# A change to a kernel

A Trainium2 kernel in raw Bass. Each change is traced through the code before it is run; then its result is given, and at the end why.

## The inputs

From the reference program:

~~~python
D_MODEL = 1024
BATCH = 1
SEQ = 1024
DEPTH = 2
CHUNK = 64
N_EVEN = (DEPTH + 1) // 2
N_ODD = DEPTH // 2
RMS_EPS = 1e-6
L2_EPS = 1e-6
F32 = jnp.float32
BRANCH_WIDTH = D_MODEL // 2
MIX_WIDTH = 2 * BRANCH_WIDTH
GDN_HEAD_DIM = 128
GDN_HEADS = BRANCH_WIDTH // GDN_HEAD_DIM
GDN_CONV = 4
SWA_HEAD_DIM = 64
SWA_Q_HEADS = BRANCH_WIDTH // SWA_HEAD_DIM
SWA_KV_HEADS = SWA_Q_HEADS // 4
SWA_KV_WIDTH = SWA_KV_HEADS * SWA_HEAD_DIM
SWA_WINDOW = 128
SWA_WINDOW_CHUNKS = SWA_WINDOW // CHUNK
REL_BUCKETS = 32
REL_MAX_DIST = SWA_WINDOW
S5_GROUP = 16
S5_GROUPS = BRANCH_WIDTH // S5_GROUP
S5_STATE = 64
RWKV_HEAD_DIM = 64
RWKV_HEADS = BRANCH_WIDTH // RWKV_HEAD_DIM
RWKV_DECAY_LORA = 64
RWKV_A_LORA = 64
RWKV_GN_EPS = 64e-5
RWKV_SHIFT_WIDTH = 3 * BRANCH_WIDTH + RWKV_DECAY_LORA + RWKV_A_LORA
EVEN_SIZES = (3 * BRANCH_WIDTH, GDN_HEADS, GDN_HEADS, BRANCH_WIDTH, BRANCH_WIDTH, SWA_KV_WIDTH, SWA_KV_WIDTH, BRANCH_WIDTH)
EVEN_COLS = sum(EVEN_SIZES)
~~~

The reference program's inputs, by name, type and shape:

~~~text
x: float32 [1, 1024, 1024]
even_norm: float32 [1, 1024]
even_w_in: float32 [1, 1024, 3336]
gdn_conv_w: float32 [1, 4, 1536]
gdn_a_log: float32 [1, 4]
gdn_dt_bias: float32 [1, 4]
gdn_out_norm: float32 [1, 128]
swa_q_norm: float32 [1, 64]
swa_k_norm: float32 [1, 64]
swa_sinks: float32 [1, 8]
even_w_out: float32 [1, 1024, 1024]
rel_bias: float32 [32, 8]
odd_norm: float32 [1, 1024]
odd_w_in: float32 [1, 1024, 3200]
s5_lambda_re: float32 [1, 32, 64]
s5_lambda_im: float32 [1, 32, 64]
s5_log_step: float32 [1, 32]
s5_b_re: float32 [1, 32, 64, 16]
s5_b_im: float32 [1, 32, 64, 16]
s5_c_re: float32 [1, 32, 16, 64]
s5_c_im: float32 [1, 32, 16, 64]
s5_d: float32 [1, 512]
s5_w_glu: float32 [1, 512, 1024]
rwkv_mu: float32 [1, 1664]
rwkv_w0: float32 [1, 512]
rwkv_w2: float32 [1, 64, 512]
rwkv_a0: float32 [1, 512]
rwkv_a2: float32 [1, 64, 512]
rwkv_k_k: float32 [1, 512]
rwkv_k_a: float32 [1, 512]
rwkv_r_k: float32 [1, 8, 64]
rwkv_ln_w: float32 [1, 512]
rwkv_ln_b: float32 [1, 512]
odd_w_out: float32 [1, 1024, 1024]
~~~

## The kernel

This version passes the check below. Parts that the changes do not touch are left out, as marked.

~~~python
from contextlib import ExitStack
import math
import numpy as np
import concourse.bass as bass
from concourse import mybir
F32 = mybir.dt.float32
F32R = mybir.dt.float32r
I32 = mybir.dt.int32
ALU = mybir.AluOpType
ACT = mybir.ActivationFunctionType
AX = mybir.AxisListType.X
D, T, P = 1024, 1024, 128
KT = D // P
NT = T // P
# ... lines 15 to 48 left out
    half, exact = 16, 8
# ... lines 50 to 58 left out
    for at, n, scale, eps in ((0, 8, 1, 64 * RMS_EPS), (8, 2, 1 / 64, RMS_EPS), (10, 4, 128, 128 * L2_EPS), (14, 4, 1, L2_EPS)):
# ... lines 60 to 78 left out
        self.ps = ctx.enter_context(nc.psum_tensor("banks", [P, 8, 512], F32))
    def sem(self, name, kept=False):
# ... lines 81 to 103 left out
    def at(self, col, shape, rows=(0, P)):
        n = int(np.prod(shape))
        (lo, area), = [(lo, area) for lo, hi, area in self.areas if lo <= col and col + n <= hi]
        v = area[rows[0]:rows[1], col - lo:col - lo + n]
        if len(shape) == 1:
            return v
        names = "abcd"[:len(shape)]
        return v.rearrange(f"p ({' '.join(names)}) -> p {' '.join(names)}", **{x: s for x, s in zip(names[1:], shape[1:])})
# ... lines 112 to 115 left out
A_BIG = 4224
A_F = [20608 + 4096 * i for i in range(7)]
A_T = 49280
GDN_INVERT = dict(blocks=A_F[3], lanes=A_F[3] + 1024, scratch=A_F[3] + 2048, corner=A_T + 3100)
R7_INVERT = [dict(blocks=blocks, scratch=A_F[6] + 1024, lanes=A_F[4] + 3072, corner=A_F[4] + 2048) for blocks in (A_F[6], A_F[4] + 1024)]
# ... lines 121 to 135 left out
def norm_transpose(co, tag, src, ahead, gained, gain=None, first=None, kept=None, stored=()):
# ... lines 137 to 148 left out
    summed, rooted, inverted, scaled, turned, gained_x, high, low_pool, low_dve, one_hot = (
        co.sem(f"{tag}_{x}") for x in ("summed", "rooted", "inverted", "scaled", "turned", "gained_x", "high", "low_pool", "low_dve", "one_hot"))
    sems = loaded + [summed, rooted, inverted, scaled, turned, gained_x, high, low_pool, low_dve, one_hot]
# ... lines 152 to 261 left out
    return dict(sync=sync, scalar=scalar, vector=vector, gpsimd=gpsimd, tensor=tensor, half_ready=half_ready, constants=constants, sems=sems)
def weight_slot(co, n):
    return co.at(A_F[5] + 1024 * (n % 3), (KT, P))
def project_ahead(co, tag, w, blocks, small=None):
    co.weights_in = [co.sem(f"{tag}_w{i}") for i in range(3)]
    co.small_in = co.sem(f"{tag}_small_in")
    co.w_split = [co.sem(f"{tag}_w_{x}") for x in ("high", "low")]
    co.projecting = co.weights_in + [co.small_in] + co.w_split
# ... lines 270 to 319 left out
def project(co, tag, w, blocks, conv_w=None, small=None, mu=None, also=None, beside=None, glu=None, norm=None):
# ... lines 321 to 336 left out
    high, low = co.w_split
# ... lines 338 to 361 left out
    banks = lambda b: co.ps[:, b:b + 2, :]
    co.u_spilled, co.finished, co.small_out = spilled, finished, small_out
    co.convolved = convolved
# ... lines 365 to 583 left out
def swa_norms(co, queries, key, gains, loads, later):
# ... lines 585 to 589 left out
    rows = co.at(A_T + 2048, (Q,))
    high, low = co.row_parts
    scale, eps = (co.at(A_CST + C_PARAM + i, (1,)) for i in range(2))
    pairs = co.pairs_r
    own_quarter = co.at(A_CST + C_QUARTER, (4,))
    quarters = [(slice(R * q, R * q + R), slice(Q * q, Q * q + Q)) for q in range(4)]
    paired, squared, summed, rooted, inverted, high_r, low_r, spread, normed, key_in, value_in, gates_in, other_in, expanded, q_squared, q_summed, q_kept = (co.sem(f"eq_{x}") for x in (
# ... lines 597 to 680 left out
    return dict(sync=sync, scalar=scalar, tensor=tensor, vector=vector, q_squared=(q_squared, HG), q_kept=(q_kept, 1), key_normed=(normed, 1), all_normed=(normed, N), value_in=(value_in, 16), gates_in=(gates_in, 16 * len(loads[2:])),
                expanded=(expanded, 1))
# ... lines 683 to 685 left out
    rows = slice(32 * b, 32 * b + 32)
    return nc.scalar.activation(dst[rows, first:first + 4, :], store[rows, first:first + 4, 32 * b:32 * b + 32], ACT.Copy)
def invert(co, tag, store, at, first_bank=0, four=False, pace=lambda t: t, paces={}, ready=None, free=None, second=37, zz_made=None):
# ... lines 689 to 696 left out
    half = [slice(0, 64), slice(64, 128)]
    bank = lambda rows, i, s: co.ps[rows, i, :].rearrange("p (m s) -> p m s", s=s)
    pair = [(first_bank + 2 * h * four, first_bank + 2 * h * four + 1) for h in range(2)]
    of_group = lambda g: first_bank + g % (4 if four else 2)
    cleared, chain, x_ready, v_ready, zeroed, x_placed, v_placed, y_made, y_out, z_made, x10_out, z_out, yy_made, yy_out, zz_out = (
        co.sem(f"{tag}_{x}") for x in ("cleared", "chain", "x_ready", "v_ready", "zeroed", "x_placed", "v_placed", "y_made", "y_out", "z_made",
                                       "x10_out", "z_out", "yy_made", "yy_out", "zz_out"))
    zz_made = zz_made or co.sem(f"{tag}_zz_made")
# ... lines 705 to 853 left out
    return dict(gpsimd=gpsimd, vector=vector, scalar=scalar, tensor=tensor, finished=finished, made=((zz_made, 4), (zz_out, 4)))
# ... lines 855 to 874 left out
def gdn_front(co, a_log, dt_bias):
# ... lines 876 to 891 left out
    rows = co.at(A_F[3] + 3072, (Q,))
    high, low = (co.rounded(f"k_rows_{n}", A_F[3] + 1024 * i, (T,)) for i, n in enumerate(("hi", "lo")))
# ... lines 894 to 896 left out
    n_st = co.at(A_F[4], (N, P))
    blocks = co.at(GDN_INVERT["blocks"], (N, 32))
    decay, scored = ([co.at(A_F[3] + 1024 + 1024 * i + 512 * c, (HG, P)) for c in range(2)] for i in range(2))
    strict = co.at(A_CST + C_UT0 + P, (P,)).rearrange("p (o t) -> p o t", o=1).to_broadcast([P, HG, P])
    ident, upper = co.at(A_CST + C_ID, (P,)), co.at(A_CST + C_UT0, (P,))
    bank = lambda b: co.ps[:, b, :].rearrange("p (h t) -> p h t", h=HG)
    loaded, on_act, on_dve, on_pe, squared, summed, rooted, inverted, high_r, low_r, spread, normed, cumulated, products, decayed, n_made, clipped, sliced, rowed, headed, dch = (
        co.sem(f"gdf_{x}") for x in ("loaded", "on_act", "on_dve", "on_pe", "squared", "summed", "rooted", "inverted", "high_r", "low_r", "spread", "normed",
                                     "cumulated", "products", "decayed", "n_made", "clipped", "sliced", "rowed", "headed", "dch"))
    co.n_sliced, co.n_made = sliced, n_made
# ... lines 907 to 910 left out
    def scalar(act):
# ... lines 912 to 916 left out
        def slices(c):
# ... lines 918 to 1031 left out
        for i, rows_ in enumerate((comb_rows, co.gc_rows)):
# ... lines 1033 to 1053 left out
    return dict(sync=sync, scalar=scalar, tensor=tensor, vector=vector)
def gdn_state(co, expanded, q_squared):
# ... lines 1056 to 1059 left out
    n_st = co.at(A_F[4], (NT * HG, P))
    G = A_BIG + 2112
    qk_at, kt_at, bv_at = ([co.at(G + 1536 * i + 512 * j, (HG, P)) for i in range(2)] for j in range(3))
    decay, grow = ([co.at(G + 3072 + 1024 * j + 512 * i, (HG, P)) for i in range(2)] for j in range(2))
    VN, R, S = co.at(G + 5120, (HG, P)), co.at(A_BIG + 15552, (HG, P)), co.at(A_T + 3072, (HG, P))
    ident, upper = co.at(A_CST + C_ID, (P,)), co.at(A_CST + C_UT0, (P,))
    incl = upper.rearrange("p (o t) -> p o t", o=1).to_broadcast([P, HG, P])
    bank = lambda b: co.ps[:, b, :].rearrange("p (h t) -> p h t", h=HG)
# ... lines 1068 to 1071 left out
    zeroed, ks, resid, vn_made, vn_out, outs, o_out, updated = (
        co.sem(f"gds_{x}") for x in ("zeroed", "ks", "resid", "vn_made", "vn_out", "outs", "o_out", "updated"))
    pairs = lambda c: [(2 * c + pair, pair, (2 * pair, 2 * pair + 1)) for pair in range(2)]
# ... lines 1075 to 1201 left out
    return dict(gpsimd=gpsimd, tensor=tensor, vector=vector, scalar=scalar)
# ... lines 1203 to 1207 left out
    co.skew = nc.dram_tensor("bias_by_query", (heads, 64 * 192), F32, kind="Internal").ap()
# ... lines 1209 to 1233 left out
    return dict(sync=sync, tensor=tensor, vector=vector)
# ... lines 1235 to 1240 left out
def swa_attend(co, sinks, zb, ahead, norms, late):
# ... lines 1242 to 1247 left out
    C, NC = 2, T // 64
# ... lines 1249 to 1254 left out
    scored, added, maxed, inverted, powered, normed, turned, pt_out, mixed, gated, dch = (
        co.sem(f"swa_{x}") for x in ("scored", "added", "maxed", "inverted", "powered", "normed", "turned", "pt_out", "mixed", "gated", "dch"))
    banks = co.ps[:, 4:4 + C, :].rearrange("p c (h t) -> p (c h) t", h=WB)
# ... lines 1258 to 1396 left out
    return dict(sync=sync, gpsimd=gpsimd, tensor=tensor, vector=vector, scalar=scalar)
NORM_PACES = dict(scalar=(0, 0.5, 4, 7), tensor=(3, 8, 10, 11), vector=(1, 2, 5, 7))
FINISH_PACES = dict(scalar=(0, 0, 0.2, 2.7, 5, 7), tensor=(0.1, 0.11, 4.5, 7, 8, 9), vector=(0, 0, 0.7, 3, 6.6, 9.6))
def delta_norm(co, x, gain, gate):
# ... lines 1401 to 1404 left out
    high, low = (co.rounded(f"eo_rows_{n}", here + 2048 + 1024 * i, (T,)) for i, n in enumerate(("hi", "lo")))
    rows = co.at(here, (Q,))
    own_quarter = co.at(A_CST + C_QUARTER, (4,))
    quarters = [(slice(32 * q, 32 * q + 32), slice(Q * q, Q * q + Q)) for q in range(4)]
    squared, summed, joined, rooted, inverted, high_r, low_r, spread, gated = (
        co.sem(f"eo_{n}") for n in ("squared", "summed", "joined", "rooted", "inverted", "high_r", "low_r", "spread", "gated"))
    normed = co.sem("eo_normed")
# ... lines 1412 to 1417 left out
        nc.scalar.activation(rows, rows, ACT.Sqrt, bias=co.at(co.eps_at[HEAD * RMS_EPS * L2_EPS], (1,)), scale=1.0 / HEAD).then_inc(rooted, 1)
# ... lines 1419 to 1465 left out
    return dict(scalar=scalar, tensor=tensor, vector=vector), normed, (gated, N)
def project_out(co, tag, w, mixed, hi_at, lo_at, res, dst, stored, paces, ready, freed, w_at, rows, early, fetched=False, fetch={}, keep=None, split=(), slots=range(KT), after=None, begin=0, split_made=(), banks_free=None):
# ... lines 1468 to 1485 left out
    summed, squared, rooted, rated = (co.sem(f"{tag}_{x}") for x in ("summed", "squared", "rooted", "rated"))
# ... lines 1487 to 1586 left out
    return dict(sync=sync, scalar=scalar, tensor=tensor, vector=vector)
def start(co):
    nc = co.nc
    co.constants_in, co.identity_in, set_ = co.sem("constants"), co.sem("identity"), co.sem("epsilons")
    co.xt = [co.rounded(f"xt_{n}", A_BIG + 8192 * i, (KT, T)) for i, n in enumerate(("hi", "lo"))]
    co.w_parts = [[co.rounded(f"w_{n}{i}", A_F[5] + 3072 + 2048 * m + 1024 * i, (KT, P)) for i in range(2)] for m, n in enumerate(("hi", "lo"))]
    co.small_parts = co.rounded("wsmall_parts", A_EARLY, (KT, 16))
    co.chunk_r = co.rounded("one_chunk", A_MISC + 992, (NT,))
    co.gc_rows = co.rounded("gc_rows", A_MISC + 864, (P,))
    co.gc_by_head = co.rounded("gc_by_head", A_BIG + 7744, (HG, P))
    co.row_parts = [co.rounded(f"rows_{n}", A_T + 1024 * i, (T,)) for i, n in enumerate(("hi", "lo"))]
    co.row_parts_big = [co.rounded(f"rows_big_{n}", A_BIG + 1024 * i, (T,)) for i, n in enumerate(("hi", "lo"))]
    co.row_parts_out = [co.rounded(f"rows_out_{n}", A_F[6] + 1024 * i, (T,)) for i, n in enumerate(("hi", "lo"))]
    co.two_pairs_r = co.rounded("two_pairs", A_T + 3632, (2, P))
    co.hot_r = co.rounded("one_hot", A_MISC + 832, (32,))
    co.pairs_r = co.rounded("pairs", A_BIG + 13504, (5, P))
    co.q_squares = co.at(A_T + 3600, (T // 4,))
    co.eps_at = {RMS_EPS: A_MISC + 568, GN_EPS: A_MISC + 569, 128 * L2_EPS: A_MISC + 570, 64 * RMS_EPS: A_MISC + 571, HEAD * RMS_EPS * L2_EPS: A_MISC + 572}
# ... lines 1605 to 1609 left out
def even_layer(co, a, cst, x, dst, following):
# ... lines 1611 to 1617 left out
    zg = nc.dram_tensor("even_gates", (2 * WB, P, T), F32, kind="Internal").ap()
# ... lines 1619 to 1633 left out
    w_in = [co.sem(f"eout_w{k}", kept=True) for k in range(3)]
    w_ahead = [(co.at(A_F[3] + 1024 * k, (D,)), a["even_w_out"][0][W + k * P:W + (k + 1) * P, :], sem) for k, sem in enumerate(w_in)]
    cleared = clearing(co, at=-20)
    norms = swa_norms(co, qb, kb, (qn, kn), [(kb, kvb[0]), (vb, kvb[1])] + [(zb[b], zg[WB + b]) for b in range(WB)], [(za[b], zg[b]) for b in range(WB)])
    side_by_side(co, cleared, norms, swa_attend(co, a["swa_sinks"][0], co.at(A_F[6], (WB, T)), w_ahead, norms, 10), gdn_state(co, norms["expanded"], norms["q_squared"]))
    kept = [co.at(A_F[4 if t < 4 else 3] + 1024 * (t % 4), (D,)) for t in range(NT)]
    out_stored = [co.sem(f"eout_stored{i}", kept=True) for i in range(3)]
    cleared = clearing(co, at=100)
    normed, delta_normed, gated = delta_norm(co, v, on, za)
# ... lines 1643 to 1648 left out
    return dict(gained=gained, kept=kept, stored=[(out_stored[i], 16 * len(range(i, NT, 3))) for i in range(3)])
SG, SP, SCH, SC8 = 32, 64, 16, 8
NPAIR = SG // 2
# ... lines 1652 to 1673 left out
        half = [co.at(A_F[0] + 3840, (2, P)), co.at(A_F[4] + 3840, (2, P))]
        whole = co.at(A_EARLY, (4, P))
        self.before = [[whole[:, 0:2, :], whole[:, 2:4, :]], half]
# ... lines 1677 to 1695 left out
    co.s5_loaded, co.b_in, co.d_in = (co.sem(f"s5_{x}", kept=True) for x in ("loaded", "b_in", "d_in"))
# ... lines 1697 to 1710 left out
    co.c_in = co.sem("s5_c_in")
    return [(co.s5.cnat[i][:, :, d, :], a[f"s5_c_{name}"][0].rearrange("g c p -> (g c) p").rearrange("(n q) p -> q n p", q=P), co.c_in)
            for i, name in enumerate(("re", "im")) for d in range(2)]
def s5_beside(co, a, u5, y5, ahead):
# ... lines 1715 to 1720 left out
    co.r7_loads = 16 * len(ahead)
    (step_out, rates, grown, angles, turned_angles, c_turned, c_taken, bp_made, ck_made, bp_turned, bp_taken, zeroed, k_made, k_out, placed,
     fed, scanned, made, y_out, cubed, tanhed, gelu, high, low, dch, ahead_in) = (co.sem(f"s5_{x}") for x in (
         "step_out", "rates", "grown", "angles", "turned_angles", "c_turned", "c_taken", "bp_made", "ck_made", "bp_turned", "bp_taken",
         "zeroed", "k_made", "k_out", "placed", "fed", "scanned", "made", "y_out", "cubed", "tanhed", "gelu", "high", "low", "dch", "ahead_in"))
    gelu_in, u_in, y_stored = ([co.sem(f"s5_{x}{b}") for b in range(WB)] for x in ("gelu_in", "u_in", "y_stored"))
    co.r7_loaded = ahead_in
# ... lines 1728 to 1761 left out
    def scalar(act):
# ... lines 1763 to 1787 left out
        def store_y(b):
            us = s.us[b % 2].rearrange("p (m g) t -> p m g t", g=2)
            for g in range(2):
                act.wait_ge(made, 2 * b + g + 1)
                nc.scalar.activation(us[:, :, g, :], co.ps[:, 4 + g, :].rearrange("p (m t) -> p m t", m=4), ACT.Copy).then_inc(y_out, 1)
            act.wait_ge(y_out, 2 * b + 2)
# ... lines 1794 to 1798 left out
        def high_of(b):
            act.wait_ge(gelu, b + 1)
            nc.scalar.activation(s.y_high[b], s.y[b], ACT.Copy).then_inc(high, 1)
# ... lines 1802 to 1829 left out
    def tensor(pe):
# ... lines 1831 to 1843 left out
        def kernels(b):
# ... lines 1845 to 1849 left out
            if b >= 2:
                pe.wait_ge(y_out, 2 * (b - 1))
# ... lines 1852 to 1867 left out
        def outputs(b):
# ... lines 1869 to 1871 left out
            if b == WB - 1:
                pe.wait_ge(y_out, 2 * b)
# ... lines 1874 to 1877 left out
            for m in range(4):
                for i in range(2):
                    for g in range(2):
                        rows = slice(64 * g, 64 * g + 64)
                        last = nc.tensor.matmul(out(g, m), s.ck[i][rows, 4 * b + m, 1:9, :].rearrange("p k c -> p (k c)"), s.before[i][m // 2][rows, m % 2, :], start=False, stop=m == 3 and i == 1)
                        if m == 3 and i == 1:
                            last.then_inc(made, 1)
# ... lines 1885 to 1912 left out
    def vector(dve):
# ... lines 1914 to 1975 left out
        for at, powers in ((4, (1, 2, 4)), (5, (8, 16)), (6, (32,)), (7, (64,))):
# ... lines 1977 to 1981 left out
            for m in powers:
                pairs = NPAIR // 2 if m == 64 else NPAIR
# ... lines 1984 to 1989 left out
        def scan(b):
# ... lines 1991 to 2007 left out
            if b:
                dve.wait_ge(made, 2 * b)
# ... lines 2010 to 2029 left out
        def low_of(b):
            dve.wait_ge(high, b + 1)
            tt(s.y_low[b], s.y[b], s.y_high[b].bitcast(F32), ALU.subtract).then_inc(low, 1)
# ... lines 2033 to 2055 left out
    return dict(sync=sync, gpsimd=gpsimd, scalar=scalar, tensor=tensor, vector=vector), dict(x=(s.y_high, s.y_low), low=low)
LOGW = -math.exp(-0.5)
class R7:
    def __init__(self, co, half):
# ... lines 2060 to 2075 left out
        self.n_st = co.at(A_BIG + 4096 * half, (NT * 4, P))
        self.blocks = co.at(R7_INVERT[half]["blocks"], (NT * 4, 32))
# ... lines 2078 to 2088 left out
def clearing(co, at=-2, still=None, only=None):
# ... lines 2090 to 2095 left out
    return dict(gpsimd=gpsimd, old=old)
def reusing(co, cleared, at):
    nc = co.nc
    reusable = co.sem("reusable")
    old = cleared["old"]
    cleared["old"] = ()
    def gpsimd(pool):
        yield 4.5
        nc.gpsimd.memset(co.at(A_MISC + 584, (1,)), 0.0).then_inc(reusable, 1)
    def waiting(eng):
        yield at
        eng.wait_ge(reusable, 1)
    co.release(old)
    return dict(gpsimd=gpsimd, tensor=waiting, vector=waiting, scalar=waiting)
def beside_preparation(d):
    return dict(
        tensor=dict(gates=(0, 0), sums=8, bonus=(d + 6.5, d + 12.5), spread=d + 14.5, pairs=lambda c: d + 30 + c),
        scalar=dict(start=0, gates=(1, 8), root=9, decay=(d + 8, d + 14), high=d + 13, slices=lambda c: d + 31 + c),
        gpsimd=dict(shift=(d + 6, d + 12), rate=(d + 17, d + 19), zero=d + 26),
        vector=dict(start=0, scan=(d, d + 6), centre=(d + 2, d + 8), keys=(d + 4, d + 10), root=d + 12, low=d + 13.5, decay=(d + 15, d + 18.5), normal=(d + 16.5, d + 17.5),
                    second=(d + 22, d + 25), late=(d + 23.5, d + 26.5), kept=lambda c: d + 30.5 + c))
BESIDE_GLU = dict(
    tensor=dict(gates=(24.5, 25), sums=25.5, bonus=(25.5, 26), spread=26.5, pairs=lambda c: 29),
    scalar=dict(start=24, gates=(24.75, 25.5), root=25.75, decay=(25.75, 26.5), high=26, slices=lambda c: 29),
# ... lines 2120 to 2126 stand in the diff
    (started, halved, made, v_placed, tanhed, rated, mixed, kk_raw, squared, summed, rooted, inverted, high_r, low_r, spread, normed, paired, centred, shifted,
     e0_out, e2_out, e1_out, formed, bonus, bout, b_rated, used, zeroed, pairs_made, kept, sliced, dch) = (co.sem(f"r7p{half}_{y}") for y in (
         "started", "halved", "made", "v_placed", "tanhed", "rated", "mixed", "kk_raw", "squared", "summed", "rooted", "inverted", "high_r", "low_r", "spread", "normed",
         "paired", "centred", "shifted", "e0_out", "e2_out", "e1_out", "formed", "bonus", "bout", "b_rated", "used", "zeroed", "pairs_made",
         "kept", "sliced", "dch"))
    startm = co.at(A_CST + C_START, (T,))
# ... lines 2133 to 2138 stand in the diff
    high, low = x.row_parts
    pairs = co.two_pairs_r
    scale, eps = (co.at(A_CST + C_PARAM + 4 + i, (1,)) for i in range(2))
    own_quarter = co.at(A_CST + C_QUARTER, (4,))
    quarters = [(slice(32 * q, 32 * q + 32), slice(Q * q, Q * q + Q)) for q in range(4)]
    strict = co.at(A_CST + C_M4 + P, (P,)).bitcast(I32)
    def tensor(pe):
        at = paces["tensor"]
        for j in range(2):
            yield at["gates"][j]
# ... lines 2149 to 2156 left out
            for h in range(2):
                for part in range(2):
                    rows_ = slice(64 * part, 64 * part + 64)
                    last = nc.tensor.matmul(banks(2 * j + part)[:, h, :], x.w2a2[rows_, cols], x.wa[rows_, h * 512:(h + 1) * 512], start=True, stop=True)
                    if h:
                        last.then_inc(made, 1)
        yield at["sums"]
        pe.wait_ge(tanhed, 2 if half else 3)
        for j in range(2):
            pe.wait_ge(squared, j + 1)
            for own, of in quarters:
                last = nc.tensor.matmul(banks(sums_at)[own, 0, 0:Q], co.at(A_CST + C_SUM2 + 31 - 2 * j, (32,)), sq[j][:, of], start=j == 0, stop=j == 1)
            last.then_inc(summed, 1)
        for j in range(2):
            yield at["bonus"][j]
# ... lines 2172 to 2175 left out
            for h in range(2):
                last = nc.tensor.matmul(banks(bonus_at[j])[:, h, :], x.rk1[j], x.late[j][:, h * 512:(h + 1) * 512], start=True, stop=True)
            last.then_inc(bonus, 1)
        yield at["spread"]
        pe.wait_ge(paired, 1)
        pe.wait_ge(low_r, 4)
        for j in range(2):
            if not half or j:
                pe.wait_ge(bout, j if half else j + 1)
            for h in range(2):
                hs = slice(512 * h, 512 * h + 512)
                nc.tensor.matmul(banks(spread_at[j])[:, h, :], pairs[:, j, :], low[:, hs], start=True, stop=False)
                last = nc.tensor.matmul(banks(spread_at[j])[:, h, :], pairs[:, j, :], high[:, hs], start=False, stop=True)
            last.then_inc(spread, 1)
        for c in range(NT):
            yield at["pairs"](c)
# ... lines 2192 to 2206 stand in the diff
        yield at["start"]
        if half:
            nc.scalar.activation(x.v[:, 1, :], x.v3_made, ACT.Copy).then_inc(v_placed, 1)
        else:
            act.wait_ge(co.convolved, 7)
            act.wait_ge(co.r7_loaded, co.r7_loads)
            nc.scalar.activation(x.wa[0:64, :], x.wa[0:64, :], ACT.Tanh).then_inc(started, 1)
        for j in range(2):
            yield at["gates"][j]
            for part, (out, bias) in enumerate(((x.lw[j], "w0"), (x.b[:, j, :], "a0"))):
                act.wait_ge(made, 2 * j + part + 1)
# ... lines 2218 to 2223 left out
            nc.scalar.activation(x.late[j], x.b[:, j, :], ACT.Identity, bias=c_("omka", j), scale=c_("k_a", j)).then_inc(mixed, 1)
            nc.scalar.activation(x.kk[:, j, :], x.k[:, j, :], ACT.Copy, scale=c_("k_k", j)).then_inc(kk_raw, 1)
            nc.scalar.activation(sq[j], x.k[:, j, :], ACT.Square, scale=c_("k_k", j)).then_inc(squared, 1)
        yield at["root"]
        act.wait_ge(summed, 2)
        nc.scalar.activation(rows, banks(sums_at)[:, 0, 0:Q], ACT.Sqrt, bias=eps, scale=scale).then_inc(rooted, 1)
        for j in range(2):
            if j:
                yield at["high"]
                act.wait_ge(inverted, 1)
                for q, (_, of) in enumerate(quarters):
                    nc.scalar.activation(high[:, of], rows, ACT.Copy, scale=own_quarter[:, q:q + 1]).then_inc(high_r, 1)
            yield at["decay"][j]
# ... lines 2237 to 2242 left out
            nc.scalar.activation(x.late[j], x.late[j], ACT.Exp).then_inc(e2_out, 1)
        for c0, c1 in ((0, 3), (3, 6), (6, 8)):
            yield at["slices"](c1)
            act.wait_ge(kept, c1)
            for b in range(4):
                own = slice(32 * b, 32 * b + 32)
                nc.scalar.activation(x.blocks[own, 4 * c0:4 * c1, :], x.n_st[own, 4 * c0:4 * c1, 32 * b:32 * b + 32], ACT.Copy).then_inc(sliced, 1)
    def gpsimd(pool):
        at = paces["gpsimd"]
        for j in range(2):
            yield at["shift"][j]
            pool.wait_ge(centred, j + 1)
            pool.wait_ge(bonus, j + 1)
            nc.gpsimd.tensor_tensor(x.late[j], x.centred[j], x.lw[j], ALU.subtract).then_inc(shifted, 1)
        for j in range(2):
            yield at["rate"][j]
            pool.wait_ge(normed, j + 1)
            nc.gpsimd.tensor_tensor(x.b[:, j, :], x.b[:, j, :], x.kk[:, j, :], ALU.mult).then_inc(b_rated, 1)
        yield at["zero"]
        if half == 0:
            pool.wait_ge(spread, 2)
            pool.wait_ge(centred, 2)
            nc.gpsimd.memset(x.n_st, 0.0).then_inc(zeroed, 1)
        else:
            pool.wait_ge(used, 4)
            nc.gpsimd.memset(x.n_st, 0.0).then_inc(zeroed, 1)
            pool.wait_ge(used, 8)
            for ring in x.ring:
                nc.gpsimd.memset(ring, 0.0).then_inc(zeroed, 1)
    def vector(dve):
# ... lines 2273 to 2286 left out
        nc.vector.tensor_copy(pairs[:, 0:2, :].rearrange("p i (m c) -> p (i m) c", c=64), bc(co.at(A_CST + C_ROW, (4,)), 64)).then_inc(paired, 1)
        for j in range(2):
# ... lines 2289 to 2299 left out
            dve.wait_ge(squared, j + 1)
            dve.wait_ge(mixed, 2 * j + 2)
            link(tt(x.k[:, j, :], x.k[:, j, :], x.late[j], ALU.mult))
            tt(x.late[j], x.r[:, j, :], x.k[:, j, :], ALU.mult).then_inc(formed, 1)
        def bonus_of(j):
            dve.wait_ge(bonus, j + 1)
            if half and j:
                dve.wait_ge(v_placed, 1)
            tt(x.bon[:, j, :], wide(bonus_at[j]), x.v[:, j, :], ALU.mult).then_inc(bout, 1)
        def decayed(j):
            dve.wait_ge(e0_out, j + 1)
            tt(x.r[:, j, :], x.r[:, j, :], x.g[j], ALU.mult).then_inc(used, 1)
            dve.wait_ge(e1_out, j + 1)
            tt(x.k[:, j, :], x.k[:, j, :], x.centred[j], ALU.mult).then_inc(used, 1)
        def normal(j):
            dve.wait_ge(spread, j + 1)
            v = x.kk[:, j, :].rearrange("p (h t) -> p h t", h=2)
            tt(v, v, banks(spread_at[j]), ALU.mult).then_inc(normed, 1)
        yield at["root"]
# ... lines 2319 to 2321 left out
        yield at["low"]
        dve.wait_ge(inverted, 1)
        for q, (_, of) in enumerate(quarters):
            dve.wait_ge(high_r, q + 1)
            nc.vector.scalar_tensor_tensor(low[:, of], rows, own_quarter[:, q:q + 1], high[:, of].bitcast(F32), ALU.mult, ALU.subtract).then_inc(low_r, 1)
        bonus_of(1)
        yield at["decay"][0]
# ... lines 2329 to 2333 left out
        yield at["decay"][1]
        decayed(1)
        for j in range(2):
            yield at["second"][j]
            dve.wait_ge(b_rated, j + 1)
            dve.wait_ge(e2_out, j + 1)
            tt(x.b[:, j, :], x.b[:, j, :], x.centred[j], ALU.mult).then_inc(used, 1)
            yield at["late"][j]
            tt(x.kk[:, j, :], x.kk[:, j, :], x.late[j], ALU.mult).then_inc(used, 1)
        for c in range(NT):
            yield at["kept"](c)
            if c == 0:
                dve.wait_ge(zeroed, 1)
# ... lines 2347 to 2354 stand in the diff
    nc = co.nc
    half = x.half
    mask = co.at(A_CST + C_M4, (3, P)).bitcast(I32)
    ident = co.at(A_CST + C_ID, (P,))
    tok = [[co.at(A_T + 384 * (2 * j + i), (3, P)) for i in range(2)] for j in range(2)]
    R, SA = (co.at(A_T + 1536 + 256 * i, (2, P)) for i in range(2))
    S = co.at(A_T + 2048 + 256 * half, (2, P))
    zeroed, turned, tok_out, pairs_made, kept, rs, r_out, solved, sa_out, ys, y_out, grown, added, updated, squared = sems.values()
    N = NT * half
    G = (NT - 1) * half
# ... lines 2365 to 2368 left out
    def gpsimd(pool):
        yield base - 9
        pool.wait_ge(prepared["v_placed"], 1)
        nc.gpsimd.memset(S, 0.0).then_inc(zeroed, 1)
    def tensor(pe):
        def unread(bank):
            nc.tensor.matmul(co.ps[:, bank, :].rearrange("p (a b) -> p a b", b=32), co.hot_r[:, 0:1].to_broadcast([P, P]),
                             co.hot_r.rearrange("p (o b) -> p o b", o=1).to_broadcast([P, 16, 32]), start=True, stop=True)
        def turn(c, j):
# ... lines 2378 to 2384 stand in the diff
                nc.tensor.transpose(turns[:, i * P:(i + 1) * P], src[:, j, c * P:(c + 1) * P], ident)
            nc.tensor.matmul(turns[:, 2 * P:3 * P], x.v[:, j, c * P:(c + 1) * P], x.centring, start=True, stop=True).then_inc(turned, 1)
        def pairs(c, j):
            ct = slice(c * P, (c + 1) * P)
            if N or c or j:
                pe.wait_ge(kept, 4 * (N + c) + 2 * j)
            for i, (key, query) in enumerate(((x.b, x.r), (x.k, x.kk), (x.k, x.r))):
                for a, rows in enumerate(halves):
                    last = nc.tensor.matmul(scores(2 * j + a)[:, i * P:(i + 1) * P], key[rows, j, ct], query[rows, j, ct], start=True, stop=True)
                    if i == 2:
                        last.then_inc(pairs_made, 1)
# ... lines 2396 to 2401 left out
        pairs(0, 0)
# ... lines 2403 to 2405 left out
        pairs(0, 1)
        pe.wait_ge(zeroed, 1 + half)
        for c in range(NT):
# ... lines 2409 to 2412 left out
            pe.wait_ge(kept, 4 * (N + c) + 4)
# ... lines 2414 to 2429 left out
            if c == 0:
                for inverse in ready:
                    pe.wait_ge(*inverse)
# ... lines 2433 to 2440 left out
            if N or c:
                pe.wait_ge(y_out, N + c)
# ... lines 2443 to 2462 left out
    def vector(dve):
        def keep(c, j):
            if N + c >= 2:
                dve.wait_ge(ys, N + c - 1)
            elif c + j == 0:
                dve.wait_ge(prepared["zeroed"], 3)
            for h in (2 * j, 2 * j + 1):
                dve.wait_ge(pairs_made, 4 * (N + c) + h + 1)
                nc.vector.copy_predicated(x.ring[c % 2][:, h, :, :], mask, scores(h).rearrange("p (s t) -> p s t", s=3)).then_inc(kept, 1)
# ... lines 2472 to 2495 left out
    def scalar(act):
# ... lines 2497 to 2505 left out
        for c in range(NT):
# ... lines 2507 to 2525 left out
            nc.scalar.activation(x.ysq[:, :, c * P:(c + 1) * P], out, ACT.Square).then_inc(squared, 1)
            nc.scalar.activation(x.kk[:, :, c * P:(c + 1) * P], out, ACT.Copy).then_inc(y_out, 1)
    return dict(gpsimd=gpsimd, tensor=tensor, vector=vector, scalar=scalar)
def gates_of(co, gates, base, free, gates_in):
    def sync(sp):
        yield base
        sp.wait_ge(*free)
        for half in range(2):
            x = R7(co, half)
            for j in range(2):
                sp.dma_start(x.zd[:, j, :], gates[WB + x.b0 + j]).then_inc(gates_in, 16)
        sp.wait_ge(gates_in, 16 * 4)
    co.gates_in = gates_in
    return dict(sync=sync)
def r7_finish(co, x, gated, first_bank, pace, after=None):
# ... lines 2541 to 2543 left out
    high, low = x.finish_rows
    pairs = co.two_pairs_r
    own_quarter = co.at(A_CST + C_QUARTER, (4,))
    quarters = [(slice(32 * q, 32 * q + 32), slice(Q * q, Q * q + Q)) for q in range(4)]
    summed, rooted, inverted, high_r, low_r, spread, scaled, done, dch = (co.sem(f"r7n{half}_{y_}") for y_ in ("summed", "rooted", "inverted", "high_r", "low_r", "spread", "scaled", "done", "dch"))
# ... lines 2549 to 2551 left out
    def tensor(pe):
        yield pace(0)
        if after is not None:
            pe.wait_ge(*after)
# ... lines 2556 to 2559 left out
        for j in range(2):
# ... lines 2561 to 2568 left out
            last.then_inc(spread, 1)
    def scalar(act):
# ... lines 2571 to 2575 left out
        for q, (_, of) in enumerate(quarters):
            nc.scalar.activation(high[:, of], rows, ACT.Copy, scale=own_quarter[:, q:q + 1]).then_inc(high_r, 1)
    def vector(dve):
# ... lines 2579 to 2584 left out
        for q, (_, of) in enumerate(quarters):
            dve.wait_ge(high_r, q + 1)
            nc.vector.scalar_tensor_tensor(low[:, of], rows, own_quarter[:, q:q + 1], high[:, of].bitcast(F32), ALU.mult, ALU.subtract).then_inc(low_r, 1)
        for j in range(2):
            y = x.kk[:, j, :]
            yield pace(5 + 3 * j)
            dve.wait_ge(spread, j + 1)
# ... lines 2592 to 2601 left out
def split_ahead(co, w, rows, mixed, mh, ml, wr, loads, loaded, base, fetched):
    nc = co.nc
    wh, wl = co.xt
    done, summed = co.finish_done, co.finish_summed
    high_m, low_m, high_w, low_w = (co.sem(f"oa_{x}") for x in ("high_m", "low_m", "high_w", "low_w"))
    N = len(mixed)
    def sync(sp):
        yield base + 1
        sp.wait_ge(summed, 1)
        for k, sem in enumerate(loaded):
            sp.dma_start(wr[k], w[rows[k]:rows[k] + P, :]).then_inc(sem, 16)
        for dst, src in loads:
            sp.dma_start(dst, src).then_inc(fetched, 16)
        sp.wait_ge(fetched, 16 * len(loads))
    def scalar(act):
        for k in range(N):
            yield base + 72.5 + 3 * k
            act.wait_ge(done, k + 1)
            nc.scalar.activation(mh[k], mixed[k], ACT.Copy).then_inc(high_m, 1)
            yield base + 74.5 + 3 * k
            act.wait_ge(loaded[k], 16)
            nc.scalar.activation(wh[:, k, :], wr[k], ACT.Copy).then_inc(high_w, 1)
    def vector(dve):
        for k in range(N):
            yield base + 73.2 + 3 * k
            dve.wait_ge(high_m, k + 1)
            nc.vector.tensor_tensor(ml[k], mixed[k], mh[k].bitcast(F32), ALU.subtract).then_inc(low_m, 1)
            yield base + 75 + 3 * k
            dve.wait_ge(high_w, k + 1)
            nc.vector.tensor_tensor(wl[:, k, :], wr[k], wh[:, k, :].bitcast(F32), ALU.subtract).then_inc(low_w, 1)
    return dict(sync=sync, scalar=scalar, vector=vector, made=(low_m, low_w), fetched=(fetched, 16 * len(loads)))
# ... lines 2633 to 2636 left out
def odd_layer(co, a, x, dst, tiles):
# ... lines 2638 to 2640 left out
    zg = nc.dram_tensor("odd_gates", (2 * WB, P, T), F32, kind="Internal").ap()
    oc = nc.dram_tensor("s5_out", (WB, P, T), F32, kind="Internal").ap()
# ... lines 2643 to 2645 left out
    blocks += [(at("zc", b), "turned_gate", zg[b]) for b in range(WB)] + [(at("zd", b), "gate", zg[WB + b]) for b in range(WB)]
    blocks += [(at("r", b), "shift", r[b]) for b in range(WB)] + [(ODD["wa"], "shift", co.at(A_F[4], (T,)))]
    first, second = R7(co, 0), R7(co, 1)
    blocks += [(at("k", b), "shift", k[b]) for b in range(WB)] + [(at("v", b), "shift", (v[:3] + [second.v3_made])[b]) for b in range(WB)]
    blocks += [(P * b, "glu", oc[b]) for b in range(WB)]
    cleared = clearing(co, at=2.5, still=co.projecting + [tiles["gained"]])
    norm = norm_transpose(co, "on", x, s5_ahead(co, a), **tiles)
    co.taken.extend(sem for sem, _ in tiles["stored"])
    norm_cleared = clearing(co, at=6, only=norm["sems"] + [sem for sem, _ in tiles["stored"]])
    s5, gelu = s5_beside(co, a, u5, y5, r7_ahead(co, a))
    project(co, "op", a["odd_w_in"][0], blocks, mu=a["rwkv_mu"][0], norm=norm, beside=together(s5, r7_prepare(co, first, BESIDE_GLU), cleared, norm_cleared),
            glu=dict(w=a["s5_w_glu"][0], gate=zg, x=gelu["x"], low=gelu["low"]))
    co.release(cleared["old"] + norm_cleared["old"])
    w_out = a["odd_w_out"][0]
    rows = [W, W + P, 0, P, 2 * P, 3 * P, W + 2 * P, W + 3 * P]
    s5_out = [co.at(A_F[4] + 3072, (T,)), co.at(A_BIG + 14336, (T,)), co.at(A_BIG + 15360, (T,)), zc[3]]
    mixed = r[:2] + s5_out + r[2:]
    high_at = [A_F[2] + 1024 * k for k in range(KT)]
    low_at = [A_F[1], A_F[1] + 1024] + [A_F[0] + 1024 * k for k in range(4)] + [A_F[1] + 2048, A_F[1] + 3072]
# ... lines 2665 to 2686 stand in the diff
          "rwkv_a2", "rwkv_k_k", "rwkv_k_a", "rwkv_r_k", "rwkv_ln_w", "rwkv_ln_b", "odd_w_out"]
def build(nc, a, cst, out):
    with ExitStack() as ctx:
        co = Core(nc, ctx)
        h = nc.dram_tensor("h_between_layers", (T, D), F32, kind="Internal").ap()
        start(co)
        tiles = even_layer(co, a, cst, a["x"][0], h, lambda: odd_ahead(co, a))
        odd_layer(co, a, h, out[0], tiles)
def kernel(**inputs):
# ... lines 2696 to 2702 left out
    out = nc.dram_tensor("out", (1, T, D), F32, kind="ExternalOutput").ap()
# ... lines 2704 to 2706 left out
~~~

## The check

Each version is built for the chip and then run in the instruction-level simulator with its race detector on. The run must end, and the outputs must be finite and agree with the reference within bounds. A version can fail by a data race, a semaphore race, a deadlock, NaN or inf, wrong values, a read of memory that it has not written, or a refusal by the build. The simulator fills memory that was never written with NaN and refuses most reads of bytes that still belong to an earlier tile. The race detector takes semaphore waits and drains, with what follows from them, as order. Queue order serves between TensorE's matmuls and transposes, except in the row-tile case below; on another engine it does not order a compute instruction's write after an earlier compute instruction's read, whatever the distance. It also counts as data races, when nothing orders them, two engines on one PSUM bank and 32-partition quadrant, reads included; two matmuls from different row tiles of one tiling mode into one bank and quadrant; and two Pool instructions in which different Q7 cores both read or both write the same 16 partitions, the cores being counted from each operand's start partition. A wait on an engine's compute instruction covers its earlier compute instructions. Most reads of SBUF or PSUM bytes last written under another tensor's name are refused, padding included.

## Change 1, to the kernel above

~~~diff
--- before.py
+++ after.py
@@ -2120,7 +2120,7 @@
     gpsimd=dict(shift=(27, 27.5), rate=(28, 28), zero=29),
     vector=dict(start=24, scan=(24.75, 25.5), centre=(25, 25.5), keys=(25, 25.5), root=25.75, low=26, decay=(26, 27), normal=(26.75, 26.75),
                 second=(27, 27.5), late=(27, 27.5), kept=lambda c: 29))
-def r7_prepare(co, x, paces):
+def r7_prepare(co, x, paces, pair_banks_free=()):
     nc = co.nc
     half, Q = x.half, T // 4
     c_ = lambda n, j: x.cols[n][:, x.b0 + j:x.b0 + j + 1]
@@ -2133,6 +2133,7 @@
     v3 = lambda ap: ap.rearrange("p (c t) -> p c t", t=P)
     banks = lambda i: co.ps[:, 2 + 2 * (i % 3):4 + 2 * (i % 3), :] if half else co.ps[:, 4 + 2 * (i % 2):6 + 2 * (i % 2), :]
     sums_at, bonus_at, spread_at = (1, (2, 3), (1, 2)) if half else (0, (1, 0), (1, 0))
+    pair_bank = lambda c: co.ps[:, 0:2, 2 * P * (c % 2):2 * P * (c % 2) + 2 * P] if half else banks(c)[:, :, 0:2 * P]
     wide = lambda i: banks(i).rearrange("p h t -> p (h t)")
     sq = x.sq
     rows = co.at(A_T + 3336, (Q,))
@@ -2192,15 +2193,15 @@
             if c == 0:
                 pe.wait_ge(used, 8)
                 pe.wait_ge(bout, 2)
-            if half and 1 <= c <= 2:
-                pe.wait_ge(normed, c)
+                for free in pair_banks_free:
+                    pe.wait_ge(*free)
             if not half and c == 0:
                 pe.wait_ge(normed, 2)
-            if c >= (3 if half else 2):
-                pe.wait_ge(kept, c - 2 if half else c - 1)
+            if c >= 2:
+                pe.wait_ge(kept, c - 1)
             for h in range(4):
                 j, rows_ = h // 2, slice(64 * (h % 2), 64 * (h % 2) + 64)
-                last = nc.tensor.matmul(banks(c)[:, h % 2, j * P:(j + 1) * P], x.b[rows_, j, c * P:(c + 1) * P], x.kk[rows_, j, c * P:(c + 1) * P], start=True, stop=True)
+                last = nc.tensor.matmul(pair_bank(c)[:, h % 2, j * P:(j + 1) * P], x.b[rows_, j, c * P:(c + 1) * P], x.kk[rows_, j, c * P:(c + 1) * P], start=True, stop=True)
             last.then_inc(pairs_made, 1)
     def scalar(act):
         at = paces["scalar"]
@@ -2347,8 +2348,8 @@
             dve.wait_ge(pairs_made, c + 1)
             nc.vector.copy_predicated(x.n_st[:, 4 * c:4 * c + 4, :].rearrange("p (j a) t -> p a j t", a=2),
                                       strict.rearrange("p (a j t) -> p a j t", a=1, j=1).to_broadcast([P, 2, 2, P]),
-                                      banks(c)[:, :, 0:2 * P].rearrange("p a (j t) -> p a j t", j=2)).then_inc(kept, 1)
-    return dict(tensor=tensor, scalar=scalar, gpsimd=gpsimd, vector=vector, sems=dict(v_placed=v_placed, kept=kept, zeroed=zeroed, sliced=sliced))
+                                      pair_bank(c).rearrange("p a (j t) -> p a j t", j=2)).then_inc(kept, 1)
+    return dict(tensor=tensor, scalar=scalar, gpsimd=gpsimd, vector=vector, sems=dict(v_placed=v_placed, used=used, zeroed=zeroed, sliced=sliced))
 def r7_state_sems(co):
     return {y: co.sem(f"r7s_{y}") for y in ("zeroed", "turned", "tok_out", "pairs_made", "kept", "rs", "r_out", "solved", "sa_out", "ys", "y_out", "grown", "added", "updated", "squared")}
 def r7_state(co, x, base, sems, prepared, ready=()):
@@ -2378,7 +2379,7 @@
             if N or c or j:
                 pe.wait_ge(tok_out, 2 * (N + c) + j)
             else:
-                pe.wait_ge(prepared["kept"], NT)
+                pe.wait_ge(prepared["used"], 8)
             if half == 0 and c < 6:
                 unread(2)
             for i, src in enumerate((x.b, x.k)):
@@ -2665,22 +2666,23 @@
     high, low = ([co.rounded(f"oa_m{n}{k}", at[k], (T,)) for k in range(2)] for n, at in (("h", high_at), ("l", low_at)))
     w_in = [co.sem(f"oout_w{k}", kept=True) for k in range(3)]
     cleared = clearing(co, at=4)
-    first_inverse, prepare = invert(co, "ri0", first.n_st, R7_INVERT[0]), r7_prepare(co, second, beside_preparation(33))
+    first_inverse = invert(co, "ri0", first.n_st, R7_INVERT[0])
+    prepare = r7_prepare(co, second, beside_preparation(33), first_inverse["made"])
     prepared = prepare["sems"]
     gates_in, zz_made, fetched = (co.sem(y) for y in ("r7_gates_in", "ri1_zz_made", "oa_fetched"))
-    again = reusing(co, cleared, at=60)
-    inverse = invert(co, "ri1", second.n_st, R7_INVERT[1], second=39, pace=lambda t: 80 + 1.4 * t, ready=(prepared["sliced"], 12), free=first_inverse["made"][0], zz_made=zz_made)
+    again = reusing(co, cleared, at=59)
+    inverse = invert(co, "ri1", second.n_st, R7_INVERT[1], second=39, pace=lambda t: 72 + 1.25 * t, ready=(prepared["sliced"], 12), free=first_inverse["made"][0], zz_made=zz_made)
     sems = r7_state_sems(co)
-    state, next_state = r7_state(co, first, 80, sems, prepared, first_inverse["made"]), r7_state(co, second, 160, sems, prepared, inverse["made"])
-    gates = gates_of(co, zg, 160, inverse["made"][0], gates_in)
-    finish = r7_finish(co, first, (co.gates_in, 64), 0, lambda t: 165 + 3.4 * t, after=(sems["squared"], NT))
-    ahead = split_ahead(co, w_out, rows, r[:2], high, low, [co.at(A_F[4] + 1024 * i, (D,)) for i in range(3)], [(s5_out[b], oc[b]) for b in range(1)], w_in, 160, fetched)
-    last_finish = r7_finish(co, second, None, 6, lambda t: 240 + max(t, 0.15), after=(sems["squared"], 2 * NT))
+    state, next_state = r7_state(co, first, 69, sems, prepared, first_inverse["made"]), r7_state(co, second, 149, sems, prepared, inverse["made"])
+    gates = gates_of(co, zg, 149, inverse["made"][0], gates_in)
+    finish = r7_finish(co, first, (co.gates_in, 64), 0, lambda t: 154 + 3.4 * t, after=(sems["squared"], NT))
+    ahead = split_ahead(co, w_out, rows, r[:2], high, low, [co.at(A_F[4] + 1024 * i, (D,)) for i in range(3)], [(s5_out[b], oc[b]) for b in range(1)], w_in, 149, fetched)
+    last_finish = r7_finish(co, second, None, 6, lambda t: 229 + max(t, 0.15), after=(sems["squared"], 2 * NT))
     side_by_side(co, cleared, first_inverse, prepare, again, state, inverse, gates, next_state, finish, ahead, last_finish,
                  project_out(co, "oout", w_out, mixed, high_at, low_at, x, dst,
                              co.output_stored, FINISH_PACES, {2: ahead["fetched"], 6: (co.finish_done, 1), 7: (co.finish_done, 2)}, (co.finish_scaled, 2), A_F[4],
                              rows=rows, early=6, fetched=w_in, fetch={2 + b: (s5_out[b], oc[b]) for b in range(1, WB)}, split=(high, low), slots=(0, 1, 2, 3, 6, 7, 4, 5),
-                             begin=240, split_made=ahead["made"], banks_free=(sems["y_out"], 2 * NT)))
+                             begin=229, split_made=ahead["made"], banks_free=(sems["y_out"], 2 * NT)))
 INPUTS = ["x", "even_norm", "even_w_in", "gdn_conv_w", "gdn_a_log", "gdn_dt_bias", "gdn_out_norm", "swa_q_norm", "swa_k_norm",
           "swa_sinks", "even_w_out", "rel_bias", "odd_norm", "odd_w_in", "s5_lambda_re", "s5_lambda_im", "s5_log_step",
           "s5_b_re", "s5_b_im", "s5_c_re", "s5_c_im", "s5_d", "s5_w_glu", "rwkv_mu", "rwkv_w0", "rwkv_w2", "rwkv_a0",
~~~

### Trace

1. Hunks in order.
 - `r7_prepare` gains `pair_banks_free=()`.
 - `pair_bank(c)`: for half 1, `co.ps[:, 0:2, 256*(c%2):+256]`, so banks 0 and 1. For half 0 it is still `banks(c)[:, :, 0:256]`, banks 4,5 or 6,7.
 - PE pair loop: the `normed` waits for c = 1, 2 go. The waits on `pair_banks_free` are added at c = 0. The `kept` wait is now c-1 from c = 2 for both halves. The matmul writes `pair_bank(c)`.
 - DVE pair copy: reads `pair_bank(c)`. The exported semaphore `kept` becomes `used`.
 - `r7_state.turn`: waits `used` 8 in place of `kept` 8.
 - `odd_layer`: `first_inverse["made"]` is passed on, and paces move (reusing 59, inverse 72 + 1.25t, state 69, next_state 149, last 229).

2. Parameter and call sites. `BESIDE_GLU` prepare for half 0 passes nothing, so its loop of frees is empty. For half 1 the pairs are `(zz_made, 4)` and `(zz_out, 4)`, matching `made=((zz_made, 4), (zz_out, 4))`. `pe.wait_ge(*free)` unpacks properly. The loop sits under `if c == 0`, so it runs once.

3. Shapes. Bank slice `co.ps[:, 0:2, 0:256]` is [128, 2, 256]. Matmul h writes `[:, h % 2, j*128:(j+1)*128]`: h=0 bank 0 columns 0-127, h=1 bank 1 columns 0-127, h=2 bank 0 columns 128-255, h=3 bank 1 columns 128-255. For c odd, 256 is added, and column 511 is the last. Each output stays in one 2 KiB bank. The DVE view `p a (j t) -> p a j t` is [128, 2, 2, 128], equal to the mask and to the destination. Legal.

4. Row tiles. h=0 and h=2 use rows 0-63 and bank 0. h=1 and h=3 use rows 64-127 and bank 1. Does the new placement mix row tiles in one bank? For c=1 the mapping `h % 2` is unchanged, so bank 0 only ever gets the upper tile and bank 1 the lower one. No PE-PE conflict here.

5. `start=True` clears bits over the whole bank and not data. Each pair matmul is a single group with `stop=True`, so the c=0 values are kept while c=1 is written. The values survive.

6. Is anyone else in banks 0 and 1 when c=0 starts? The first inverse has default `first_bank=0`, `four=False`, so it holds banks 0 and 1. The added waits cover its final matmul and the evacuation that `zz_out` counts. The lines inside `invert` are left out, so further accesses are not traced.

7. Now the loop for half 1, PE against DVE.
 - c=0: PE waits `used` 8, `bout` 2, the frees. It writes banks 0,1 columns 0-255, and `pairs_made` = 1.
 - DVE c=0: waits `zeroed` 1 and `pairs_made` 1, reads banks 0,1 columns 0-255 on all 128 partitions, then `kept` = 1.
 - PE c=1: `if c == 0` is false, `if not half and c == 0` is false, `if c >= 2` is false. No wait at all. It writes banks 0,1 columns 256-511.
 So the c=1 matmuls and the c=0 `copy_predicated` touch the same two banks in all four quadrants with no order between them.

8. Do disjoint columns excuse this? The Trainium skill's PSUM page says that a different address in the same bank and quadrant still collides, and that PSUM must be guarded by bank and quadrant. The check counts it likewise, reads included. Disjoint columns do not close it.

9. Could a wait elsewhere on the PE queue close it? Pair paces are d + 30 + c with d = 33: c=0 at 63, c=1 at 64, and DVE copies at 63.5, 64.5. The state's base is 69 and the second inverse begins at 72. The first inverse's final results were waited for at c=0. No printed PE wait between 63 and 64 names a DVE instruction later than the c=0 copy. A `yield` places an instruction in the stream and gives no semaphore order.

10. Middle trip, c=4: `pe.wait_ge(kept, 3)` proves that copies 0, 1 and 2 are done. Copy 3 reads banks 0,1 columns 256-511 while PE writes columns 0-255 of the same banks. Last trip, c=7: `kept` 6 proves copies 0-5, and copy 6 is still free to run. Every trip from 1 to 7 has this gap. The count c-1 protects a half-bank from overwriting but leaves the previous copy unordered.

11. Half 0 for comparison: c=0 in banks 4,5 and c=1 in 6,7, and c=2 waits `kept` 1 before returning to 4,5. That count is right where alternate trips use different banks, and it is wrong for the half-bank ring. Before the change, half 1 had three bank pairs and `kept` c-2, also sound.

12. Removed `normed` waits for c = 1, 2 protected banks 4-7 (`spread_at = (1, 2)`). Half 1 pairs leave those banks. For c = 0, `used` 8 is the last DVE `late` product, issued after both `normal` calls. The removal closes.

13. `turn` with `used` 8. Its reads are `x.b`, `x.k`, `x.v`, `x.centring`, `ident` and, through `unread`, `co.hot_r` for half 0, and it writes state banks. The `prepared` dictionary is from half 1's prepare, whose spread and bonus reads in banks 2-7 precede the eighth `used` on DVE, and a wait covers earlier ones. `bonus_of(1)` is also earlier. The counter reaches 4 in `decayed` and 4 in second/late, so 8 is reachable. The bank map of `turns` and `scores` is left out.

14. S memset moves to 69 - 9 = 60. S for half 0 is A_T+2048 to A_T+2304, `rows` of prepare starts at A_T+3336, and `co.row_parts` ends at A_T+2048. Whether `x.row_parts` is that pair is not printed. `reusing` at 59 precedes pace 60 in the streams. No fault shown.

15. Second inverse in banks 0 and 1: its `ready=(prepared["sliced"], 12)` follows from `kept` 8, since the last ACT slices wait for `kept` 8. Where the body places that wait is left out, so nothing is claimed.

16. Weighing. Steps 7 and 10 give a same-bank PE write and DVE read on seven trips, unordered on every schedule, with the whole wait block printed. No cyclic wait or bad shape was found that would come earlier. Values would be expected to be right in order, so the race detector should be the first to object, at the c=1 pair matmul of the second half.

Verdict before the run: it fails with a data race (chance of passing: 5 in 100).

### Result

The version failed with a data race.

~~~text
PsumBankConflict: PSUM bank conflict (core 0): DVE READ(banks) and the earlier PE WRITE(banks) both use PSUM bank 0, partitions 0-31, and nothing orders them: the earlier instruction is PE instruction #4718 and engine DVE is only synchronized with PE instructions through #4711.
Prior Instruction I-9248 :  PE Matmult out=[dt.float32@banks_set+384:[[4096, 128], [1, 128]]] in=[dt.float32@features_51_set+21632:[[28672, 64], [1, 128]], dt.float32@features_51_set+23680:[[28672, 64], [1, 128]]] start_tensor_calc=True stop_tensor_calc=True tile_size=(64, 128) tile_position=(0, 0) 
Current Instruction I-11491 : DVE CopyPredicated wait:S[r7p1_pairs_made]>=1 out=[dt.float32@big_50_set+4096:[[16384, 128], [128, 2], [256, 2], [1, 128]]] in=[dt.int32@constants_49_set+512:[[4224, 128], [0, 2], [0, 2], [1, 128]], dt.float32@banks_set:[[4096, 128], [512, 2], [1, 256]]]  update:S[r7p1_kept]++1
~~~

## Trying a fix

Steps 7 and 10 found it. `banks_set+384` is the c=1, h=2 output in bank 0, and the reader waiting `pairs_made>=1` is the c=0 copy, synchronized with PE only through #4711, short of #4718. From c=1, half 1 needs `kept` c; half 0 keeps c-1.

~~~diff
--- before.py
+++ after.py
@@ -2198,6 +2198,6 @@
             if not half and c == 0:
                 pe.wait_ge(normed, 2)
-            if c >= 2:
-                pe.wait_ge(kept, c - 1)
+            if c >= (1 if half else 2):
+                pe.wait_ge(kept, c if half else c - 1)
             for h in range(4):
                 j, rows_ = h // 2, slice(64 * (h % 2), 64 * (h % 2) + 64)
~~~

Before trip c of half 1, `kept` c proves copies 0 to c-1 done, so no copy reads banks 0 and 1 while PE writes them. The counts run from 1 to 7 out of 8, and copy c-1 is paced at 62.5 + c, before the matmuls at 63 + c, so no cycle is expected. The remaining risk is a hidden fault in the left-out lines: the earlier state start on `used` 8, or the second inverse in banks 0 and 1. Chance of passing: 83 in 100.

The patched version passed the check.

The run confirms the forecast: nothing else failed under the check. It does not test `used` 8 or the frees alone, and the patched version was not run on a chip. The patch cures the fault, since each half 1 trip from c = 1 waits for the previous copy. It gives up the overlap of copy c-1 with matmuls c. The column halves stay in the code, but with this wait the order no longer needs them. The use of banks 0 and 1 and the `used` export stay as the change made them.

## Why change 1 failed

The deciding rule is bank and quadrant, not address; the check's text and the Trainium skill's PSUM page both state it. The earlier kernel rotated half 1 over three bank pairs, so consecutive chunks never shared a bank.

A chip would be harmed too when the accesses overlap: that page says such a collision raises `PSUM_COLLISION` and mostly gives the reader wrong data (not run).

The trace in hindsight. The forecast before the run was right, by the right cause. Step 7 decided it by finding chunk 1 with "No wait at all", and step 8 closed the excuse of disjoint columns. Step 10's figures hold when recounted. Step 16 is false in one detail: it expects the objection "at the c=1 pair matmul of the second half". The message objects at the DVE copy of chunk 0, I-11491, with the chunk 1 matmul as the earlier access. Steps 6, 13, 14 and 15 rest partly on left-out lines. The failed run alone does not settle them; the patched version keeps the `used` export and the `pair_banks_free` waits and passes, which supports steps 6 and 13.

To carry over. When a PSUM ring is packed from separate banks into column halves of the same banks, recheck every wait by bank and quadrant: a count that protects each half from being overwritten does not keep the next write apart from the read of the other half.
